# A change to a kernel

A Trainium2 kernel in raw Bass. Each change is traced through the code before it is run; then its result is given, and at the end why.

## The inputs

From the reference program:

~~~python
D_MODEL = 1024
BATCH = 1
SEQ = 512
DEPTH = 2
N_A = (DEPTH + 1) // 2
N_B = DEPTH - N_A
GLA_HEADS = 4
QK_DIM = D_MODEL // 2
V_DIM = D_MODEL
DK = QK_DIM // GLA_HEADS
DV = V_DIM // GLA_HEADS
GATE_RANK = 16
GATE_NORMALIZER = 16.0
CHUNK = 64
A_IN_DIM = 2 * QK_DIM + V_DIM + GATE_RANK + V_DIM
SB_HEADS = 16
SB_HEAD_DIM = D_MODEL // SB_HEADS
SB_DIM = SB_HEADS * SB_HEAD_DIM
Q_BLOCK = 128
N_GROUPS = 4
EXPERTS_PER_GROUP = 4
N_EXPERTS = N_GROUPS * EXPERTS_PER_GROUP
TOP_K = 2
D_EXPERT = D_MODEL // 2
RMS_EPS = 1e-6
kernel_name = "yoco_gla_stickbreaking_hmoe"
_drawn_inputs = setup_inputs
def setup_inputs(seed: int = 0) -> dict:
    key = jax.random.key(seed)
    ks = iter(jax.random.split(key, 32))
    f32 = jnp.float32
    def nrm(shape, scale):
        return jax.random.normal(next(ks), shape, f32) * scale
    def gain(shape):
        return 1.0 + 0.01 * jax.random.normal(next(ks), shape, f32)
    D = D_MODEL
    return {
        "x": jax.random.normal(next(ks), (BATCH, SEQ, D), f32),
        "a_norm": gain((N_A, D)),
        "a_w_in": nrm((N_A, D, A_IN_DIM), D ** -0.5),
        "a_w_gk2": nrm((N_A, GATE_RANK, QK_DIM), GATE_RANK ** -0.5),
        "a_b_gk2": nrm((N_A, QK_DIM), 0.01),
        "a_o_norm": gain((N_A, DV)),
        "a_w_out": nrm((N_A, V_DIM, D), V_DIM ** -0.5),
        "kv_norm": gain((D,)),
        "w_kv": nrm((D, 2 * SB_DIM), D ** -0.5),
        "b_norm": gain((N_B, D)),
        "b_w_q": nrm((N_B, D, SB_DIM), D ** -0.5),
        "b_w_out": nrm((N_B, SB_DIM, D), SB_DIM ** -0.5),
        "m_norm": gain((DEPTH, D)),
        "m_w_group": nrm((DEPTH, D, N_GROUPS), D ** -0.5),
        "m_b_group": nrm((DEPTH, N_GROUPS), 0.01),
        "m_w_expert": nrm((DEPTH, D, N_EXPERTS), D ** -0.5),
        "m_b_expert": nrm((DEPTH, N_EXPERTS), 0.01),
        "m_w_gate": nrm((DEPTH, N_EXPERTS, D, D_EXPERT), D ** -0.5),
        "m_w_up": nrm((DEPTH, N_EXPERTS, D, D_EXPERT), D ** -0.5),
        "m_w_down": nrm((DEPTH, N_EXPERTS, D_EXPERT, D), D_EXPERT ** -0.5),
        "final_norm": gain((D,)),
    }
def setup_inputs(seed=0):
    import zlib
    import numpy as np
    out = dict(_drawn_inputs(seed))
    spreads = {}
    factors = {'a_b_gk2': 3.748,
     'kv_norm': 4.57,
     'b_norm': 7.94,
     'm_b_group': 2.79,
     'm_b_expert': 3.998,
     'final_norm': 5.898}
    for name, (base, spread) in spreads.items():
        noise = np.random.default_rng([zlib.crc32(name.encode()), seed]).standard_normal(out[name].shape)
        drawn = base * np.exp(spread * noise) if base else spread * noise
        out[name] = __import__('jax').numpy.asarray(drawn.astype(out[name].dtype))
    for name, factor in factors.items():
        out[name] = (out[name] * factor).astype(out[name].dtype)
    return out
~~~

## The kernel

This version passes the check below. Parts that the changes do not touch are left out, as marked.

~~~python
from contextlib import ExitStack
import concourse.bass as bass
import numpy as np
from concourse import mybir
F32 = mybir.dt.float32
F32R = mybir.dt.float32r
BF16 = mybir.dt.bfloat16
I32 = mybir.dt.int32
U32 = mybir.dt.uint32
ALU = mybir.AluOpType
ACT = mybir.ActivationFunctionType
AX = mybir.AxisListType
P = 128
D = 1024
T = 512
NT = T // P
KT = D // P
# ... lines 18 to 24 left out
NCH = T // CHUNK
SH, SD = 16, 64
PAIRS = SH // 2
ZW = [T - P * i for i in range(NT)]
ZA, ZB, ZG = slice(0, 2 * T), slice(2 * T, 3 * T), slice(3 * T, 5 * T)
ZPARTS = [ZA, ZB, ZG]
ZC = 5 * T // 2
# ... lines 32 to 35 left out
CAP = 96
# ... lines 37 to 42 left out
STEPS_OVER = (T - 1) // CAP
XG = 4
STEPS = 4
BK = 4
BN = 512
# ... lines 48 to 62 left out
def trunk(nc, x, a_norm, a_w_in, a_w_gk2, a_b_gk2, a_o_norm, a_w_out, kv_norm, w_kv, b_norm, b_w_q,
          b_w_out, m_norm, m_w_group, m_b_group, m_w_expert, m_b_expert, m_w_gate, m_w_up, m_w_down,
          final_norm, out):
    with ExitStack() as ctx:
# ... lines 67 to 70 left out
        rows = nc.dram_tensor("normed_rows", [T, D], F32).ap()
# ... lines 72 to 76 left out
        xn = sb("xn", [P, NT, D])
        with nc.sbuf_tensor("xT_f", [P, 4, BW], F32) as xT_f:
            pass
        xT_hi = sb("xT_hi", [P, KT, T], F32R)
        xT_lo = sb("xT_lo", [P, KT, T], F32R)
# ... lines 82 to 92 left out
        with nc.sbuf_tensor("pad_r", [P, 14336 + DV], F32R) as pad_r:
# ... lines 94 to 96 left out
        pad = sb("pad", [P, 14336 + DV])
# ... lines 98 to 101 left out
        before = sb("before", [P, P], BF16)
# ... lines 103 to 122 left out
        over = sb("over", [1, MAX_OVER + 1], I32)
        def region(start, width):
            return pad[:, start:start + width]
        raw_slots = [raw[:, s, :] for s in range(RAW)]
        hi_slots, lo_slots = ([w[:, s, :] for s in range(SPLIT)] for w in (w_hi, w_lo))
        pair_slots = [t[:, 2 * n:2 * n + 2, :] for t in (raw, w_f, xT_f) for n in range(2)]
        pair_slots.append(xn[:, :, :].rearrange("p (b i) n -> p b (i n)", b=2))
        for layer in range(LAYERS):
            hi_slots.append(pad_r[:, 4096 * layer:4096 * layer + BW])
            lo_slots.append(pad_r[:, 4096 * layer + BW:4096 * layer + 2 * BW])
        qT = region(0, 2048).rearrange("p (h t) -> p h t", h=GH)
        kT = region(2048, 2048).rearrange("p (h t) -> p h t", h=GH)
        kinv = region(4096, 2048).rearrange("p (h t) -> p h t", h=GH)
        gate = region(6144, 2048).rearrange("p (h t) -> p h t", h=GH)
        lrT = pad[0:RANK, 4096:4096 + T]
        wgk2 = pad[0:RANK, 4096 + T:4096 + 2 * T]
        v = region(8192, 4096).rearrange("p (i n) -> p i n", i=NT)
        states = [region(n, 1024).rearrange("p (h e) -> p h e", h=GH) for n in (12288, 13312, 2048, 3072)]
        reset = region(12288, T)
        onorm = region(14336, DV)
        sg = raw[:, 2:4, :].rearrange("p s n -> p (s n)").rearrange("p (i n) -> p i n", i=NT)
        cum = xn[:, 0:2, :].rearrange("p a (b t) -> p (a b) t", b=2)
        kT1 = region(0, 4096).rearrange("p (q t) -> p q t", q=KT)
        qT1 = region(4096, 4096).rearrange("p (q t) -> p q t", q=KT)
# ... lines 147 to 152 stand in the diff
        xg = pad[0:CAP, 3072:3072 + D]
        sil2, hid2, y2 = region(4096, 3 * P), region(4608, 3 * P), region(5120, 6 * P)
        xe = [s_f[:, ZC * n:ZC * n + KT * CAP].rearrange("p (k c) -> p k c", k=KT) for n in range(2)]
        he = [s_f[:, n:n + BK * CAP].rearrange("p (k c) -> p k c", k=BK) for n in (ZC + KT * CAP, KT * CAP)]
        sil = pad[0:CAP, 4096:4096 + F]
        hid = pad[0:CAP, 4608:4608 + F]
        y_sb = pad[0:CAP, 8192:8192 + D]
        over_raw = region(9728, BW)
        last_rows = pad[0:CAP, 11776:11776 + T]
        ht_over = [pad_r[:, 12288 + n * BK * CAP:12288 + (n + 1) * BK * CAP].rearrange("p (k c) -> p k c", k=BK) for n in (0, 1)]
        y_rows = [xn[:, i, :] for i in range(NT)] + [region(D * i, D) for i in range(NT)]
        rstd_row = region(12800, T)
        xg_hi, xg_lo = (t[:, 0:KT * CAP].rearrange("p (k c) -> p k c", k=KT) for t in (s_hi, s_lo))
        lr_hi, lr_lo = (t[:, 0:KT * RANK].rearrange("p (k c) -> p k c", k=KT) for t in (s_hi, s_lo))
        diag = region(13312 + P, NT * P).rearrange("p (i t) -> p i t", i=NT)
        gain_rows = pad[0:5 * KT, 13312:13312 + P]
        free = [6144]
        def scratch(*shape):
            n = int(np.prod(shape))
            free[0] += n
            t = region(free[0] - n, n)
# ... lines 174 to 176 left out
        lg = region(13312, NT * NR).rearrange("p (i e) -> p i e", i=NT)
        beats = region(13312 + NT * NR, 4 * NT * NR)
# ... lines 179 to 199 left out
        hT = [region(9216 + D * n, D) for n in range(2)]
# ... lines 201 to 214 left out
        A = sems("gains_loaded small_loaded hi_done act_chain ssq_done rs_first xT_hi_done panel_out lr_hi_done first_hi bc_out "
                 "gate_ln gate_exp ktok_out half_squared o_squared xn_scaled router_exp z_exp z_ln "
                 "weights_done oT_hi_done hT_out router_loaded rows_stored")
        V = sems("lo_done first_lo dve_chain gains_out qk_out lr_ready ms_ready diag_ready xn_ready xT_lo_done h_half gates_in "
                 "gate_abs gate_cum q_dec k_inv gate_toend k_toend att_out state_done og_ready r_ready hT_half "
                 "group_diff second_diff sel_ready places_ready tokens_ready quads_ready pos_ready last_list combined rstd_ready z_abs L_done L_lo_done oT_lo_done")
        M = sems("gains_tr bc_done blk_used xT_tr lr_done gates_done ktok_tr att_done upd_done inter_done out_half hT_tr logits_done "
                 "ranks_done lists_done last_tr last_done z_half za_done zb_done zg_done sums_done av_done")
        G = sems("consts pool_chain masked sg_ready L_hi_done La_lo_done gain_loaded zeroed over_ended")
# ... lines 224 to 226 left out
        E = expert_sems("first", "x_loaded1 x_loaded2 x_loaded3 x_in h_in")
# ... lines 228 to 237 left out
        ve, se, te, ge = nc.vector, nc.scalar, nc.tensor, nc.gpsimd
# ... lines 239 to 289 left out
        LAST = 4 + E_BLOCKS * (NE - 2)
        Y_STORES = 2
        def out_banks(j, half):
            return ps[:, 4 + 2 * (j % 2) + half, :]
        def h_halves(layer, j, half):
            return 2 * NT * layer + 2 * j + half + 1
        def by_group(t):
            return t.rearrange("p (g c) -> p g c", g=GROUPS)
        def out_halves(layer, j, half):
            at = 2 * half + j if layer == 0 and j < 2 else 2 * j + half
            return 2 * (NT - 1) * layer + at + 1
        def panel_banks(p):
            return slice(4 * (p % 2), 4 * (p % 2) + 4)
        def z_of(q, part):
            first = (0, 1024, 2560)[2 * q % 3] if part == 0 else 2048 if part == 1 else (0, 1024, 2560)[(2 * q + 1) % 3]
            return psf[:, first:first + (T if part == 1 else 2 * T)]
        def block_of(part, r, i):
            first = {0: T * r, 1: T * r, 2: 2 * P * r, 3: T * r + 3 * P}[i]
            return slice(first, first + ZW[i])
# ... lines 309 to 316 stand in the diff
        BY_PE = (1, 2, 3)
        def added(layer, i, k):
            ends = [2 if t in BY_PE else 3 for t in range(NT)]
            return sum(ends) * layer + sum(ends[:i]) + (min(k, 1) if i in BY_PE else k) + 1
        def last_banks(layer, i):
            first = D * i if layer else D * min(i, 1)
            return psf[:, first:first + D]
        XT = [0, NT, None, 2 * NT]
        def tile_banks(turn, i):
            first = D * (i % 2) + (0 if turn == 1 else 2048)
            return psf[:, first:first + D]
        def tile_of(t, i):
            return t[:, :, P * i:P * (i + 1)]
        def wait_h(eng, event, i):
            if event == 0:
                eng.wait_ge(x_loaded[i], 16)
            else:
                eng.wait_ge(V["combined"], added(event // 2 - 1, i, 2))
        def over_loop(eng, layer, tile):
# ... lines 336 to 343 left out
        def _(sp):
# ... lines 345 to 406 left out
            for i in range(NT):
# ... lines 408 to 411 left out
                sp.dma_start(out[0, i * P:(i + 1) * P, :], xn[:, i, :]).then_inc(out_stored, 16)
            sp.wait_ge(out_stored, 16 * NT)
        @block.scalar
        def _(act):
            def split(c):
                act.wait_ge(*raw_of(c))
                if used_before_split(c):
                    act.wait_ge(M["blk_used"], used_before_split(c))
                hi, raw_block = hi_slots[split_slot(c)], raw_slots[raw_slot(c)]
                if gain_of(c) is None:
                    se.copy(hi, raw_block).then_inc(A["hi_done"], 1)
                    return
                for kk in range(BK):
                    n, cols = KT * gain_of(c) + BK * (c % 2) + kk, slice(BN * kk, BN * (kk + 1))
                    ins = se.activation(hi[:, cols], raw_block[:, cols], ACT.Copy, scale=gainT[:, n:n + 1])
                    if c == 0 and kk < BK - 1:
                        ins.then_inc(A["first_hi"], 1)
                ins.then_inc(A["hi_done"], 1)
# ... lines 430 to 443 left out
            def rsqrt_first(first, last):
                norms[0] += 1
                act.wait_ge(V["ms_ready"], norms[0])
                se.activation(y1[:, first:last], ms[:, first:last], ACT.Ln).then_inc(A["act_chain"], 1)
                act.wait_ge(A["act_chain"], norms[0])
                se.activation(y0[:, first:last], y1[:, first:last], ACT.Exp, scale=-0.5).then_inc(A["rs_first"], 1)
            def out_tiles(layer):
                def squares(j, first, last, n):
                    act.wait_ge(V["h_half"], h_halves(layer, j, last // BN - 1))
                    se.activation(xn[:, j, first:last], h[:, j, first:last], ACT.Square,
# ... lines 454 to 459 left out
                def rows_out(j):
                    act.dma_start(rows[j * P:(j + 1) * P, :], xn[:, j, :]).then_inc(A["rows_stored"], 16)
# ... lines 462 to 474 left out
                se.activation(xn[:, j, :], xn[:, j, :], ACT.Copy, scale=rstd[:, j:NT]).then_inc(A["xn_scaled"], 1)
# ... lines 476 to 478 left out
                se.activation(gd, gd, ACT.Exp).then_inc(A["router_exp"], 1)
                act.wait_ge(V["second_diff"], layer + 1)
                se.activation(ex, dd, ACT.Exp).then_inc(A["router_exp"], 1)
            def squares_of(event, i):
                wait_h(act, event, i)
                junk = {0: xn[:, i, :], 2: y_rows[2 * i], 4: region(4096 + D * i, D)}[event]
                se.activation(junk, h[:, i, :], ACT.Square, accum_out=ss[:, i:i + 1]).then_inc(A["ssq_done"], 1)
            def norm_squares(event, first=0, last=NT):
                for i in range(first, last):
                    squares_of(event, i)
                rsqrt_first(first, last)
# ... lines 490 to 492 left out
            def rstd_row_out(event):
                act.wait_ge(M["bc_done"], event // 2 + 1)
                se.activation(rstd_row, ps[:, 6, :], ACT.Copy, scale=-1.0).then_inc(A["bc_out"], 1)
            def panel_out_tokens(p, last_block, dst, func=ACT.Copy):
                act.wait_ge(M["blk_used"], last_block + 1)
                for i in range(NT):
                    ins = se.activation(dst[:, i, :], ps[:, 4 * (p % 2) + i, :], func, scale=rstd[:, i:i + 1])
# ... lines 500 to 519 left out
            se.activation(cum, cum, ACT.Exp, scale=-1.0).then_inc(A["gate_ln"], 1)
            act.wait_ge(A["gate_ln"], 1)
            se.activation(cum, cum, ACT.Ln, bias=1.0).then_inc(A["gate_ln"], 1)
            split(4)
            act.wait_ge(V["gate_cum"], GH)
            se.activation(gate, cum, ACT.Exp, scale=1.0 / GATE_NORM).then_inc(A["gate_exp"], 1)
            se.activation(kinv, cum, ACT.Exp, scale=-1.0 / GATE_NORM).then_inc(A["gate_exp"], 1)
            split(5)
            act.wait_ge(V["gate_toend"], 1)
            se.activation(gate, gate, ACT.Exp, scale=1.0 / GATE_NORM).then_inc(A["gate_exp"], 1)
# ... lines 530 to 542 left out
            def o_squares(i):
                act.wait_ge(M["inter_done"], 2 * i + 1)
                o = o_of(i)
                if i < NT - 1:
                    se.copy(xn[:, i, :], o)
# ... lines 548 to 587 left out
            def y_out_of_parts(i, used, g=0, stored=None):
                act.wait_ge(M["blk_used"], number(used, g))
                if stored is not None:
# ... lines 591 to 594 left out
            def experts(layer):
# ... lines 596 to 628 left out
                if layer + 1 < LAYERS:
                    split((layer + 1) * L_BLOCKS)
                    split((layer + 1) * L_BLOCKS + 1)
                act.wait_ge(M["blk_used"], B + NE * E_BLOCKS)
                act.wait_ge(G["over_ended"], layer + 1)
                y_out(E, I + NE - 1)
                act.wait_ge(E["y_stored"], 16 * Y_STORES * (NE - 1) * (layer + 1))
            out_tiles(0)
            experts(0)
            B = L_BLOCKS
            se.preload_act_table_set(LN_EXP)
            split(B + 2)
            for i in range(NT):
                tile_hi(3, i)
                squares_of(2, i)
            rsqrt_first(0, NT)
            rstd_row_out(2)
            split(B + 3)
            panel_out_tokens(8, B + 1, v[:, :, 0:BN])
# ... lines 648 to 661 stand in the diff
                act.wait_ge(M["sums_done"], 3 * q + (2, 1, 3)[part])
                se.activation(wt[:, ZPARTS[part]], z_of(q, part), ACT.Exp).then_inc(A["weights_done"], 1)
            def oT_hi(q):
                act.wait_ge(M["av_done"], q + 1)
                se.copy(xT_hi[:, q, :], ps[:, 7, :]).then_inc(A["oT_hi_done"], 1)
# ... lines 667 to 672 stand in the diff
                    z_exp(q + 1, 0)
                    z_ln(q + 1, 0)
                weights(q, 1)
                weights(q, 0)
                if q:
                    oT_hi(q - 1)
                weights(q, 2)
                if more:
                    for part in (1, 2):
                        z_exp(q + 1, part)
                        z_ln(q + 1, part)
            oT_hi(PAIRS - 1)
            split(B + 14)
            split(B + 15)
            out_tiles(1)
            experts(1)
            se.preload_act_table_set(LN_EXP)
            norm_squares(4, 0, 2)
            norm_squares(4, 2, NT)
            act.wait_ge(V["rstd_ready"], LAYERS + 2)
            act.wait_ge(V["xn_ready"], NT * LAYERS + 2)
            se.activation(xn[:, 2, :], xn[:, 2, :], ACT.Copy, scale=rstd[:, 2:3]).then_inc(A["xn_scaled"], 1)
        @block.vector
        def _(dve):
            link = Chain(dve, V["dve_chain"])
            def split(c):
                if c:
                    dve.wait_ge(A["hi_done"], splits(c))
                lo, hi, raw_block = lo_slots[split_slot(c)], hi_slots[split_slot(c)], raw_slots[raw_slot(c)]
                if gain_of(c) is None:
                    ve.tensor_tensor(lo, raw_block, hi, ALU.subtract).then_inc(V["lo_done"], 1)
                    return
                for kk in range(BK):
                    n, cols = KT * gain_of(c) + BK * (c % 2) + kk, slice(BN * kk, BN * (kk + 1))
                    if c == 0:
                        dve.wait_ge(*((A["first_hi"], kk + 1) if kk < BK - 1 else (A["hi_done"], 1)))
                    ins = ve.scalar_tensor_tensor(lo[:, cols], raw_block[:, cols], gainT[:, n:n + 1], hi[:, cols],
                                                  ALU.mult, ALU.subtract)
                    if c == 0 and kk < BK - 1:
                        ins.then_inc(V["first_lo"], 1)
                ins.then_inc(V["lo_done"], 1)
            norms = [0]
            def refine(first, last, final=0):
                norms[0] += 1
                dve.wait_ge(A["rs_first"], norms[0])
                a, b, m, o = (t[:, first:last] for t in (y0, y1, ms, rstd))
# ... lines 719 to 726 left out
            def mean_square(event, first, last):
                dve.wait_ge(A["ssq_done"], NT * (event // 2) + last)
                ve.tensor_scalar(ms[:, first:last], ss[:, first:last], 1.0 / D, EPS, ALU.mult, ALU.add).then_inc(V["ms_ready"], 1)
# ... lines 730 to 735 left out
            def normed(use, tiles=range(NT)):
                dve.wait_ge(G["gain_loaded"], 16 * (use + 1))
                for i in tiles:
                    ve.scalar_tensor_tensor(xn[:, i, :], h[:, i, :], rstd[:, i:i + 1], gain[:, :],
                                            ALU.mult, ALU.mult).then_inc(V["xn_ready"], 1)
            def tile_lo(turn, i):
                dve.wait_ge(A["xT_hi_done"], XT[turn] + i + 1)
                ve.tensor_tensor(tile_of(xT_lo, i), tile_banks(turn, i).rearrange("p (k t) -> p k t", k=KT), tile_of(xT_hi, i),
                                 ALU.subtract).then_inc(V["xT_lo_done"], 1)
            def panel_out_features(p, last_block, dst, scale=1.0):
                dve.wait_ge(M["blk_used"], last_block + 1)
                dve.wait_ge(A["bc_out"], 1 if p < 8 else 2)
                ve.scalar_tensor_tensor(dst, ps[:, panel_banks(p), :], scale,
                                        rstd_row.unsqueeze(1).broadcast_to([P, NT, T]),
                                        ALU.mult, ALU.mult).then_inc(V["qk_out"], 1)
# ... lines 751 to 755 left out
            def out_tiles(layer):
# ... lines 757 to 769 left out
                def times_gain(half):
                    cols = slice(half * BN, (half + 1) * BN)
                    return ve.tensor_tensor(xn[:, j, cols], h[:, j, cols], gain[:, cols], ALU.mult)
# ... lines 773 to 807 left out
            ve.tensor_tensor(lr_lo, lr_raw[:, :, :], lr_hi, ALU.subtract).then_inc(V["lr_ready"], 1)
# ... lines 809 to 823 left out
            link(ve.scalar_tensor_tensor(gate, gate, 0.0, cum, ALU.min, ALU.subtract))
# ... lines 825 to 827 left out
            panel_out_features(2, 3, qT, DK ** -0.5)
            dve.wait_ge(A["gate_exp"], 1)
            dve.wait_ge(V["qk_out"], 1)
# ... lines 831 to 836 left out
            ve.tensor_tensor(gate_c, cum_c[:, :, CHUNK - 1:CHUNK].broadcast_to([P, GH * NCH, CHUNK]), cum_c,
                             ALU.subtract).then_inc(V["gate_toend"], 1)
# ... lines 839 to 841 left out
            panel_out_features(3, 5, kT)
            dve.wait_ge(V["qk_out"], 2)
# ... lines 844 to 875 left out
            def gated(i):
                refine(GH * i, GH * (i + 1))
                dve.wait_ge(G["sg_ready"], 1)
                for j in range(GH):
                    o = xn[:, i, DV * j:DV * (j + 1)]
# ... lines 881 to 905 left out
            def x_lo(S, i):
                for f in (0, 1):
                    dve.wait_ge(S["x_hi"], 2 * i + (f + 1))
                    ve.tensor_tensor(xg_lo[:, 4 * f:4 * f + 4, :],
                                     ps[:, 4 + f, 0:4 * CAP].rearrange("p (k c) -> p k c", k=4),
                                     xg_hi[:, 4 * f:4 * f + 4, :], ALU.subtract).then_inc(S["x_lo"], 1)
# ... lines 912 to 940 left out
            def h_lo(S, i, out, hi):
                dve.wait_ge(S["h_hi"], i + 1)
                ve.tensor_tensor(out, ps[:, 6, 0:BK * CAP].rearrange("p (k c) -> p k c", k=BK), hi,
                                 ALU.subtract).then_inc(S["h_lo"], 1)
            def experts(layer):
# ... lines 946 to 949 left out
                def step(i, s, turn, n, between=lambda: None, behind=lambda: None):
                    if s is not None:
# ... lines 952 to 968 left out
                def tile(j):
                    dve.wait_ge(S["turn"], j + 1)
                    x_lo(S, j)
                    for b in range(6):
                        dve.wait_ge(W["hi"], 6 * j + (b + 1))
                        ve.tensor_tensor(lo_slots[b % SPLIT], over_raw, hi_slots[b % SPLIT],
                                         ALU.subtract).then_inc(W["lo"], 1)
# ... lines 976 to 988 left out
            def tokens_in(bank, first, width):
                link(ve.tensor_copy(token_f[:, 0:width], ps[0:CAP, bank, width:2 * width]))
                tt(token[:, first:first + width], ps[0:CAP, bank, 0:width], token_f[:, 0:width], ALU.add).then_inc(V["tokens_ready"], 1)
# ... lines 992 to 996 left out
            def router(layer):
# ... lines 998 to 1005 left out
                link(tt(margin, row_sum, col_sum, ALU.subtract))
# ... lines 1007 to 1029 left out
                tt(gd, lg[:, :, 0:NG], over4(gm, NG), ALU.subtract).then_inc(V["group_diff"], 1)
                link(red(m12.rearrange("p k i -> p (k i)"), mm, AX.X, ALU.add))
                tt(dd, m12[:, 1, :], m12[:, 0, :], ALU.subtract).then_inc(V["second_diff"], 1)
                dve.wait_ge(M["lists_done"], 3 * layer + 1)
                tokens_in(4, 0, NE)
            def overflow_places(layer):
# ... lines 1036 to 1046 left out
                link(tt(ovbase, ovend, ovn, ALU.subtract),
# ... lines 1048 to 1052 left out
                link(stt(base_k, base_k, float(NE - 1), e_k, ALU.add, ALU.subtract))
# ... lines 1054 to 1102 left out
            combine(0, 0)
            combine(0, 1, (0, 1))
            tile_lo(3, 0)
            combine(0, 1, (2,))
            combine(0, 2)
            tile_lo(3, 1)
            combine(0, 3)
            for i in (2, 3):
                tile_lo(3, i)
            split(B + 2)
            norm_scale(2)
            diagonals()
            for n in range(3, 8):
                split(B + n)
            panel_out_features(10, B + 5, kT1[:, 0:4, :])
            split(B + 8)
            split(B + 9)
            panel_out_features(11, B + 7, kT1[:, 4:8, :])
            split(B + 10)
# ... lines 1122 to 1141 stand in the diff
            def late_parts(q):
                z_abs(q, 1)
# ... lines 1144 to 1153 stand in the diff
                    z_abs(q + 1, 0)
                log_om(q, 2)
                L_lo_part(q, 2)
                if q + 1 < PAIRS:
                    log_om(q + 1, 0)
                if q:
                    oT_lo(q - 1)
                if q + 1 < PAIRS:
                    late_parts(q + 1)
            oT_lo(PAIRS - 1)
            split(B + 14)
            split(B + 15)
            out_tiles(1)
            router(1)
            experts(1)
            def final_rows(i, factor=True):
                if factor:
                    normed(2, [i])
                else:
                    ve.tensor_tensor(xn[:, i, :], h[:, i, :], gain[:, :], ALU.mult).then_inc(V["xn_ready"], 1)
# ... lines 1174 to 1187 left out
        def _(pe):
# ... lines 1189 to 1205 left out
            def dense_first(p, c, turn, event, first, between, between_half, behind=lambda i: None):
# ... lines 1207 to 1213 left out
                    for kk in range(BK):
                        k, s = BK * n + kk, split_slot(c + n)
                        if by_quarters:
                            pe.wait_ge(*((V["first_lo"], kk + 1) if kk < BK - 1 else (V["lo_done"], 1)))
                        part, wide = slice(P * j, P * (j + 1)), slice(BN * kk, BN * (kk + 1))
                        ins = three(ps[:, 4 * (p % 2) + j, :], xT_hi[:, k, part], xT_lo[:, k, part],
                                    hi_slots[s][:, wide], lo_slots[s][:, wide], start=k == 0, stop=k == KT - 1)
                    if j == NT - 1:
                        ins.then_inc(M["blk_used"], 1)
                transposed_tile(turn, event, 0)
                first()
                for j in range(NT):
                    if j == NT - 1:
                        pe.wait_ge(V["xT_lo_done"], XT[turn] + NT)
                        between()
                    half(j, 0)
                    if j < NT - 1:
                        transposed_tile(turn, event, j + 1)
                        behind(j + 1)
# ... lines 1233 to 1240 stand in the diff
                        for j in range(4):
                            part = slice(P * j, P * (j + 1))
                            wide = slice(BN * kk, BN * (kk + 1))
                            cols = slice(BN * kk + P * j, BN * kk + P * (j + 1))
                            o = ps[:, 4 * (p % 2) + j, :]
                            s = split_slot(c + n)
                            if feature_major:
                                ops = hi_slots[s][:, cols], lo_slots[s][:, cols], xT_hi[:, k, :], xT_lo[:, k, :]
                            else:
                                ops = xT_hi[:, k, part], xT_lo[:, k, part], hi_slots[s][:, wide], lo_slots[s][:, wide]
                            ins = three(o, *ops, start=k == 0, stop=k == KT - 1)
                    ins.then_inc(M["blk_used"], 1)
            def gains_transposed():
                pe.wait_ge(A["gains_loaded"], 16 * 5)
                te.transpose(ps[:, 7, 0:5 * KT], gain_rows, ident[0:5 * KT, 0:5 * KT]).then_inc(M["gains_tr"], 1)
            pe.wait_ge(G["consts"], 1)
            def gate_input(k):
                if k == 0:
                    pe.wait_ge(V["lr_ready"], 2)
# ... lines 1260 to 1266 left out
            def token_factors():
                pe.wait_ge(G["consts"], 2)
# ... lines 1269 to 1275 left out
            dense(2, 2, True)
            pe.wait_ge(V["gates_in"], GH)
            dense(3, 4, True)
            pe.wait_ge(V["qk_out"], 1)
            dense(4, 6, False)
            pe.wait_ge(V["qk_out"], 2)
            dense(5, 8, False)
            pe.wait_ge(A["panel_out"], 2)
            dense(6, 10, False)
# ... lines 1285 to 1316 left out
            def within(i):
                if i == 0:
                    pe.wait_ge(V["att_out"], NT + 1)
                pe.wait_ge(G["masked"], 2 * i + 2)
# ... lines 1321 to 1335 left out
            def og_transposed(i):
# ... lines 1337 to 1339 left out
                for k in range(KT):
                    ins = te.transpose(tile_banks(1, i)[:, P * k:P * (k + 1)], xn[:, i, P * k:P * (k + 1)], ident[:, :])
# ... lines 1342 to 1461 left out
            def experts(layer):
# ... lines 1463 to 1472 left out
                def up(i, p, m, g=0, reuse=True):
# ... lines 1474 to 1476 left out
                    for kind in (0, 1):
                        for n in (0, 1):
# ... lines 1479 to 1483 left out
                            def w_block(k, parts, part):
                                first = BN * (k % BK)
                                return w[:, :, first + BN // parts * part:first + BN // parts * (part + 1)]
# ... lines 1487 to 1489 left out
                def down(i, p, m, g=0):
# ... lines 1491 to 1497 left out
                    def w_block(k, parts, part):
                        first = D * (k % 2) + D // parts * part
                        return w[:, k // 2, first:first + D // parts]
# ... lines 1501 to 1503 left out
                def down_by_token(i, p):
# ... lines 1505 to 1508 left out
                    for k in range(BK):
                        for n in range(2):
                            first = D * (k % 2) + BN * n
                            ins = te.matmul(ps[0:CAP, 2 + n, :], he[1][:, k, :], w[:, k // 2, first:first + BN],
# ... lines 1513 to 1591 left out
                for j in range(NT):
                    ins = te.matmul(o, ones_b[:, :], sel_b[:, j, :], start=j == 0, stop=j == NT - 1)
                ins.then_inc(M["ranks_done"], 1)
                kept_warm(1)
                lists(2 * layer + 1, 4, NE)
            out_proj(0)
            router(0)
            experts(0)
            B = L_BLOCKS
            def last_behind(i):
                if i + 1 < NT:
                    last_to_tokens(0, (i + 1,))
            last_to_tokens(0, (0, 1))
            dense_first(8, B, 3, 2, lambda: None, lambda: None, lambda: rstd_row_sums(2), last_behind)
            pe.wait_ge(A["bc_out"], 2)
            dense(9, B + 2, False)
            pe.wait_ge(A["panel_out"], 5)
            dense(10, B + 4, True)
            pe.wait_ge(A["panel_out"], 6)
# ... lines 1611 to 1618 stand in the diff
                return te.matmul(z_of(q, part)[:, a + first:a + min(last, ZW[i])], kT1[rows, q, P * i:P * (i + 1)],
                                 qT1[rows, q, P * i + first:min(P * i + last, T)], start=start, stop=True,
                                 skip_group_check=True)
            def mask(q, i, r):
                a = block_of(PART_OF[i], r, i).start
                return te.matmul(z_of(q, PART_OF[i])[:, a:a + P], ident_b[:, :], neg_mask[:, :], start=False, stop=True,
                                 skip_group_check=True)
            def early_scores(q):
                if q >= 2:
                    pe.wait_ge(A["weights_done"], 3 * (q - 2) + 3)
                score(q, 0, 1)
                score(q, 1, 1)
                score(q, 0, 3, start=False)
                score(q, 1, 3, start=False)
                for i in (1, 3):
                    for r in range(2):
                        ins = mask(q, i, r)
                ins.then_inc(M["za_done"], 1)
            def late_scores(q):
                if q:
                    pe.wait_ge(A["weights_done"], 3 * (q - 1) + 2)
                score(q, 0, 2).then_inc(M["z_half"], 1)
                score(q, 1, 0, 0, 2 * P)
                score(q, 0, 0, 0, 2 * P)
                pe.wait_ge(M["z_half"], q + 1)
                score(q, 1, 2, start=False)
                score(q, 0, 0, 2 * P, T, start=False)
                score(q, 1, 0, 2 * P, T, start=False)
                mask(q, 2, 0)
                mask(q, 2, 1).then_inc(M["zb_done"], 1)
                mask(q, 0, 0)
                mask(q, 0, 1).then_inc(M["zg_done"], 1)
            def add_sums(q, i, j):
                for r in range(2):
                    o = z_of(q, PART_OF[i])[:, block_of(PART_OF[i], r, i)][:, P * (j - i):ZW[i]]
                    for t in (L_hi, L_lo):
                        ins = te.matmul(o, (neg_tri if i == j else neg_one)[:, :],
# ... lines 1656 to 1665 stand in the diff
                add_sums(q, 1, 2).then_inc(M["sums_done"], 1)
                pe.wait_ge(V["L_done"], unit(q, 2))
                for j in (1, 3, 2):
                    add_sums(q, 0, j)
                pe.wait_ge(V["L_lo_done"], 2 * q + 2)
                add_sums(q, 0, 0).then_inc(M["sums_done"], 1)
            def values(q):
                pe.wait_ge(A["weights_done"], 3 * q + 3)
                if q:
                    pe.wait_ge(V["oT_lo_done"], q)
                for j in range(NT):
                    for r in range(2):
                        at = ZPARTS[PART_OF[j]].start + block_of(PART_OF[j], r, j).start
# ... lines 1679 to 1691 stand in the diff
                if q + 2 < PAIRS:
                    early_scores(q + 2)
            out_proj(1)
            router(1)
            experts(1)
            last_to_tokens(1, range(NT))
        @block.gpsimd
        def _(pool):
            link = Chain(pool, G["pool_chain"])
            gains = [m_norm[0], m_norm[1], final_norm]
            def load_gain(use):
                if use:
                    pool.wait_ge(V["xn_ready"], NT * use)
                pool.dma_start(gain[:, :], gains[use].partition_broadcast(P)).then_inc(G["gain_loaded"], 16)
            def select(dst, src, op, fill, step, channel, base=0):
                return ge.affine_select(out=dst, in_=src, compare_op=op, fill=fill, base=base,
                                        pattern=[[step, dst.shape[-1]]], channel_multiplier=channel)
            link(ge.memset(ident[:, :], 0.0))
            select(ident[:, :], ident[:, :], ALU.not_equal, 1.0, -1, 1).then_inc(G["consts"], 1)
            ge.memset(neg_one[:, :].bitcast(F32), -1.0)
            ge.memset(zeros[:, :], 0.0)
            for t, val in ((ident_b, 0.0), (neg_mask, 0.0), (before, 1.0), (ones_b, 1.0), (one16, 1.0)):
                ge.memset(t[:, :], val)
            ge.memset(neg_tri[:, :].bitcast(F32), -1.0)
            ge.memset(parity[:, :], 0.0)
            link(ge.memset(reset, 1.0))
            link(ge.memset(parity[0:SD, 0:1], 1.0))
            link(ge.memset(parity[SD:P, 1:2], 1.0))
# ... lines 1720 to 1723 left out
            ge.memset(reset.rearrange("p (c t) -> p c t", t=CHUNK)[:, :, 0:1], 0.0)
            for t, step, base, channel in ((place[:, 0, :], -1, 0, 0), (place[:, 1, :], -1, 1, 0), (caps[:, :], CAP, CAP, 0),
                                           (index[:, :], 1, 0, 0), (token_id[:, 0, :], 0, 0, 1),
                                           (token_id[:, 1, 0:NT], P, 0, 0), (token_id[:, 1, NT:2 * NT], P, 0, 0)):
                last = ge.iota(t, pattern=[[step, t.shape[-1]]], base=base, channel_multiplier=channel,
                               allow_small_or_imprecise_dtypes=True)
            last.then_inc(G["consts"], 1)
# ... lines 1731 to 1733 left out
            with pool.Fori(0, MAX_OVER + 1) as i:
                pool.dma_start(table[bass.ds((i + NE - 1) * CAP, CAP), :].rearrange("p (r n) -> p r n", n=256),
                               zero_row).then_inc(G["zeroed"], 16)
            for i in range(NT):
                pool.wait_ge(V["att_out"], i + 1 + i // 2)
                att = kinv[:, i, :].rearrange("p (a q) -> p a q", q=P)
                ge.affine_select(out=att, in_=att, compare_op=ALU.is_ge, fill=0.0, base=0,
                                 pattern=[[0, GH], [1, P]], channel_multiplier=-1).then_inc(G["masked"], 1)
                pool.wait_ge(G["masked"], 2 * i + 1)
                ge.memset(att[0:CHUNK, :, CHUNK:P], 0.0).then_inc(G["masked"], 1)
            pool.wait_ge(A["panel_out"], 4)
            sg3 = sg.rearrange("p i (j e) -> p (i j) e", e=DV)
            ge.tensor_tensor(sg3, sg3, onorm.unsqueeze(1).broadcast_to([P, NT * GH, DV]), ALU.mult).then_inc(G["sg_ready"], 1)
            def experts(layer):
# ... lines 1748 to 1756 left out
                def column_copy(S, tile, slot):
                    ge.tensor_copy(token_now[:, slot:slot + 1], token[:, bass.ds(tile, 1)]).then_inc(S["column"], 1)
# ... lines 1759 to 1773 left out
                for i in range(1, NE):
# ... lines 1775 to 1777 left out
                    first = (i - 1) * CAP
                    pool.dma_start(table[bass.ds(first, HALF), :].rearrange("t (n c) -> n t c", n=2),
                                   y2[:, 0:D // 2]).then_inc(E["y_stored"], 16)
                    pool.dma_start(table[bass.ds(first + HALF, REST), :].rearrange("t (n c) -> n t c", n=4),
                                   y2[:, D // 2:D - 2 * P]).then_inc(E["y_stored"], 16)
                pool.wait_ge(E["x_in"], I + NE)
                pool.wait_ge(G["zeroed"], 16 * (MAX_OVER + 1))
                S = O[layer]
                def tile(j):
                    column_copy(S, j + NE, 0)
                    pool.wait_ge(S["column"], j + 1)
                    pool.sem_inc(S["column_seen"], 1)
                    gather(S, token_now[:, 0:1])
                    pool.wait_ge(S["y_out"], j + 1)
                    pool.sem_inc(S["out_seen"], 1)
                    store(S, (j + NE) * CAP)
                    pool.wait_ge(S["y_stored"], 16 * j + 16)
                    pool.sem_inc(S["turn"], 1)
                pool.sem_inc(S["turn"], 1)
                over_loop(pool, layer, tile)
                pool.sem_inc(G["over_ended"], 1)
                pool.wait_ge(E["y_stored"], 16 * Y_STORES * (NE - 1) * (layer + 1))
                for n, (i, k) in enumerate(COMBINE):
                    pool.indirect_dma_start(out=y_rows[n], out_offset=None, in_=table,
                                            in_offset=bass.IndirectOffsetOnAxis(ap=pos[:, k, i:i + 1], axis=0)).then_inc(E[f"x_loaded{i}"], 16)
            experts(0)
            def L_hi_part(q, part):
                pool.wait_ge(V["L_done"], unit(q, part))
# ... lines 1806 to 1815 stand in the diff
                L_hi_part(q, 0)
                La_lo_part(q)
                L_hi_part(q, 1)
            L_hi_part(PAIRS - 1, 2)
            pool.wait_ge(V["L_lo_done"], 2 * PAIRS)
            load_gain(1)
            experts(1)
_INS = ["x", "a_norm", "a_w_in", "a_w_gk2", "a_b_gk2", "a_o_norm", "a_w_out", "kv_norm", "w_kv", "b_norm",
        "b_w_q", "b_w_out", "m_norm", "m_w_group", "m_b_group", "m_w_expert", "m_b_expert", "m_w_gate",
        "m_w_up", "m_w_down", "final_norm"]
def kernel(**inputs):
    import numpy as np
    import concourse.bacc as bacc
    from concourse.bass_utils import run_bass_kernel_spmd
    nc = bacc.Bacc("TRN2", target_bir_lowering=False, num_devices=1)
    arrays, args = {}, []
    for name in _INS:
        a = np.ascontiguousarray(inputs[name])
        arrays[f"in_{name}"] = a
        args.append(nc.dram_tensor(f"in_{name}", a.shape, mybir.dt.from_np(a.dtype), kind="ExternalInput").ap())
    args.append(nc.dram_tensor("out_h", [1, T, D], F32, kind="ExternalOutput").ap())
    trunk(nc, *args)
    return run_bass_kernel_spmd(nc, [arrays], core_ids=[0]).results[0]["out_h"]
~~~

## The check

Each version is built for the chip and then run in the instruction-level simulator with its race detector on. The run must end, and the outputs must be finite and agree with the reference within bounds. A version can fail by a data race, a semaphore race, a deadlock, NaN or inf, wrong values, a read of memory that it has not written, or a refusal by the build. The simulator fills memory that was never written with NaN and refuses most reads of bytes that still belong to an earlier tile.

## Change 1, to the kernel above

~~~diff
--- before.py
+++ after.py
@@ -147,6 +147,7 @@
         rawf = raw[:, 0:2, :].rearrange("p s n -> p (s n)")
         wt = rawf[:, 0:5 * T]
         zt = [rawf[:, 5 * T:7 * T], rawf[:, 7 * T:8 * T], gain[:, :]]
+        zt_first = xn[:, 0, :]
         L_hi = [pad_r[:, 12288:12288 + 4 * T], s_hi[:, 0:T], xn_r[:, 4 * T:6 * T]]
         L_lo = [xn_r[:, 0:4 * T], s_lo[:, 0:T], xn_r[:, 6 * T:8 * T]]
         xq = region(0, XG * 3 * P * 2).rearrange("p (b n) -> p b n", b=XG)
@@ -309,8 +310,11 @@
         PART_OF = [2, 0, 1, 0]
         def unit(q, part):
             return 3 * q + part + 1
+        def zt_of(q, part):
+            return zt_first if (q, part) == (0, 0) else zt[part]
         def L_of(t, q, part):
-            return t[0][:, 2 * T * (q % 2):2 * T * (q % 2) + 2 * T] if part == 0 else t[part]
+            first = 2 * T * ((q + (t is L_hi)) % 2)
+            return t[0][:, first:first + 2 * T] if part == 0 else t[part]
         def o_of(i):
             return psf[:, 2048 + 1024 * (i % 2):3072 + 1024 * (i % 2)]
         COMBINE = [(i, k) for i in range(NT) for k in range(2)]
@@ -648,14 +652,14 @@
             split(B + 4)
             split(B + 5)
             panel_out_tokens(9, B + 3, v[:, :, BN:2 * BN])
-            for n in range(6, 14):
+            for n in range(6, 13):
                 split(B + n)
             def z_exp(q, part):
                 act.wait_ge(V["z_abs"], unit(q, part))
-                se.activation(zt[part], zt[part], ACT.Exp, scale=-1.0).then_inc(A["z_exp"], 1)
+                se.activation(zt_of(q, part), zt_of(q, part), ACT.Exp, scale=-1.0).then_inc(A["z_exp"], 1)
             def z_ln(q, part):
                 act.wait_ge(A["z_exp"], unit(q, part))
-                se.activation(zt[part], zt[part], ACT.Ln, bias=1.0).then_inc(A["z_ln"], 1)
+                se.activation(zt_of(q, part), zt_of(q, part), ACT.Ln, bias=1.0).then_inc(A["z_ln"], 1)
             def weights(q, part):
                 if part == 1 and q:
                     act.wait_ge(M["av_done"], q)
@@ -667,6 +671,8 @@
             for part in range(3):
                 z_exp(0, part)
                 z_ln(0, part)
+                if part == 0:
+                    split(B + 13)
             for q in range(PAIRS):
                 more = q + 1 < PAIRS
                 if more:
@@ -1122,20 +1128,18 @@
             split(B + 11)
             panel_out_features(12, B + 9, qT1[:, 0:4, :], SD ** -0.5)
             split(B + 12)
-            panel_out_features(13, B + 11, qT1[:, 4:8, :], SD ** -0.5)
-            split(B + 13)
             def z_abs(q, part):
                 dve.wait_ge(M[("za_done", "zb_done", "zg_done")[part]], q + 1)
                 if q:
                     dve.wait_ge(*((G["La_lo_done"], q), (V["L_lo_done"], 2 * q - 1), (V["L_lo_done"], 2 * q))[part])
-                ve.tensor_scalar(zt[part].bitcast(I32), z_of(q, part).bitcast(I32), 0x7FFFFFFF, None,
+                ve.tensor_scalar(zt_of(q, part).bitcast(I32), z_of(q, part).bitcast(I32), 0x7FFFFFFF, None,
                                  ALU.bitwise_and).then_inc(V["z_abs"], 1)
             def log_om(q, part):
                 dve.wait_ge(A["z_ln"], unit(q, part))
-                ve.scalar_tensor_tensor(zt[part], z_of(q, part), 0.0, zt[part], ALU.max, ALU.add).then_inc(V["L_done"], 1)
+                ve.scalar_tensor_tensor(zt_of(q, part), z_of(q, part), 0.0, zt_of(q, part), ALU.max, ALU.add).then_inc(V["L_done"], 1)
             def L_lo_part(q, part):
                 dve.wait_ge(G["L_hi_done"], unit(q, part))
-                ve.tensor_tensor(L_of(L_lo, q, part), zt[part], L_of(L_hi, q, part), ALU.subtract).then_inc(V["L_lo_done"], 1)
+                ve.tensor_tensor(L_of(L_lo, q, part), zt_of(q, part), L_of(L_hi, q, part), ALU.subtract).then_inc(V["L_lo_done"], 1)
             def oT_lo(q):
                 dve.wait_ge(A["oT_hi_done"], q + 1)
                 ve.tensor_tensor(xT_lo[:, q, :], ps[:, 7, :], xT_hi[:, q, :], ALU.subtract).then_inc(V["oT_lo_done"], 1)
@@ -1144,10 +1148,12 @@
                 z_abs(q, 2)
                 log_om(q, 1)
                 L_lo_part(q, 1)
+            z_abs(0, 0)
+            log_om(0, 0)
+            panel_out_features(13, B + 11, qT1[:, 4:8, :], SD ** -0.5)
+            split(B + 13)
             router_weights(1)
             dve.wait_ge(V["lo_done"], splits(B + 13))
-            z_abs(0, 0)
-            log_om(0, 0)
             late_parts(0)
             for q in range(PAIRS):
                 if q + 1 < PAIRS:
@@ -1233,8 +1239,10 @@
                     else:
                         between_half()
                     half(j, 1)
-            def dense(p, c, feature_major):
+            def dense(p, c, feature_major, middle=lambda: None):
                 for n in (0, 1):
+                    if n:
+                        middle()
                     pe.wait_ge(V["lo_done"], splits(c + n))
                     for kk in range(BK):
                         k = BK * n + kk
@@ -1611,8 +1619,6 @@
             dense(11, B + 6, True)
             pe.wait_ge(V["qk_out"], 3)
             dense(12, B + 8, True)
-            pe.wait_ge(V["qk_out"], 4)
-            dense(13, B + 10, True)
             def score(q, r, i, first=0, last=T, start=True):
                 rows, part = slice(SD * r, SD * (r + 1)), PART_OF[i]
                 a = block_of(part, r, i).start
@@ -1656,10 +1662,11 @@
                                         L_of(t, q, PART_OF[j])[:, block_of(PART_OF[j], r, j)],
                                         start=False, stop=True, skip_group_check=True)
                 return ins
-            def sums(q):
+            def early_sums(q):
                 pe.wait_ge(G["La_lo_done"], q + 1)
                 for i, j in ((1, 1), (3, 3), (1, 3)):
                     add_sums(q, i, j)
+            def late_sums(q):
                 pe.wait_ge(V["L_lo_done"], 2 * q + 1)
                 add_sums(q, 2, 2)
                 add_sums(q, 2, 3).then_inc(M["sums_done"], 1)
@@ -1679,13 +1686,19 @@
                         ins = te.matmul(ps[SD * r:SD * (r + 1), 7, P * j:T], v[:, j, P * q + SD * r:P * q + SD * (r + 1)],
                                         wt[:, at:at + ZW[j]], start=j == 0, stop=j == NT - 1, skip_group_check=True)
                 ins.then_inc(M["av_done"], 1)
-            pe.wait_ge(V["qk_out"], 5)
-            early_scores(0)
+            def first_scores():
+                pe.wait_ge(V["qk_out"], 5)
+                early_scores(0)
+            pe.wait_ge(V["qk_out"], 4)
+            dense(13, B + 10, True, first_scores)
+            early_sums(0)
             pe.wait_ge(V["qk_out"], 6)
             late_scores(0)
             early_scores(1)
             for q in range(PAIRS):
-                sums(q)
+                if q:
+                    early_sums(q)
+                late_sums(q)
                 if q + 1 < PAIRS:
                     late_scores(q + 1)
                 values(q)
@@ -1806,10 +1819,10 @@
                 pairs_done = q if part == 1 else q if part == 2 else q - 1
                 if pairs_done > 0:
                     pool.wait_ge(M["sums_done"], 3 * pairs_done)
-                ge.tensor_copy(L_of(L_hi, q, part), zt[part]).then_inc(G["L_hi_done"], 1)
+                ge.tensor_copy(L_of(L_hi, q, part), zt_of(q, part)).then_inc(G["L_hi_done"], 1)
             def La_lo_part(q):
                 pool.wait_ge(G["L_hi_done"], unit(q, 0))
-                ge.tensor_tensor(L_of(L_lo, q, 0), zt[0], L_of(L_hi, q, 0), ALU.subtract).then_inc(G["La_lo_done"], 1)
+                ge.tensor_tensor(L_of(L_lo, q, 0), zt_of(q, 0), L_of(L_hi, q, 0), ALU.subtract).then_inc(G["La_lo_done"], 1)
             for q in range(PAIRS):
                 if q:
                     L_hi_part(q - 1, 2)
~~~

### Trace

1. The hunks, in order.
- `zt_first = xn[:, 0, :]` is a new view of xn columns 0 to 1023.
- `zt_of` selects it for (0, 0). `L_of` flips the parity of the half used by `L_hi[0]` only.
- ACT: splits B+6 to B+12, then `z_exp(0,0)`, `z_ln(0,0)`, then `split(B+13)`. Operands become `zt_of`.
- DVE: `z_abs(0,0)` and `log_om(0,0)` move ahead of `panel_out_features(13)`, `split(B+13)` and `router_weights(1)`.
- PE: `dense` gets a `middle` hook. Panel 13 runs `first_scores` between its two blocks, and `sums` is cut into `early_sums` and `late_sums`, with `early_sums(0)` ahead of `late_scores(0)`.
- Pool: `L_hi_part` and `La_lo_part` read `zt_of`.

2. Counts of `qk_out`. Panels 2, 3, 10, 11, 12 and 13 give 1 to 6. `first_scores` waits for 5, which is panel 12. Panel 12 wrote `qT1[:, 0:4, :]` from banks 0-3, so the banks are drained and `qT1[:, 0]` is present. Panels 10 and 11 wrote kT1 under counts 3 and 4. `early_scores(0)` reads only index q=0 of both, so all its operands exist.

3. Do the scores disturb panel 13's open accumulation? `z_of(0,0)` has `2*0 % 3 = 0`, hence psf 0:1024, banks 0 and 1. Panel 13 uses `4*(13 % 2)`, banks 4-7, with `start=k == 0` only in its first block. The Trainium skill's PSUM page limits a first matmul's clearing to its own bank and quadrants, so the partial sums in 4-7 survive. Within the scores, r=0 writes bank 0 and r=1 writes bank 1, since `block_of` starts at `T * r`. Different row tiles therefore stay in different banks. Closed.

4. Is there a cycle among the engines?
- PE block B+10 needs lo_done of B+10 and `qk_out` 4, both earlier on DVE. It then increments `blk_used` inside the n loop, before `middle`.
- `middle` needs `qk_out` 5. DVE produces it after `split(B+11)` and before `split(B+12)`, waiting only for `blk_used` of B+9.
- PE increments `za_done` to 1. Its second block needs lo_done of B+11, already issued by DVE.
- DVE `split(B+12)` needs ACT's hi of B+12. Its slot condition is left out; even if it names B+10 or B+11, those blocks need nothing from `split(B+12)`.
- DVE `z_abs(0,0)` gives z_abs 1. ACT runs exp and ln, giving z_ln 1. DVE `log_om(0,0)` gives L_done 1.
- ACT `split(B+13)` follows, and at worst waits for panel 13's blocks. DVE panel 13 waits for `blk_used` of B+11, then its own `split(B+13)` waits for hi_done.
- Pool sees L_done 1, writes hi and then lo, and gives `La_lo_done` 1. PE's `early_sums(0)` passes, then waits for `qk_out` 6, which DVE produces independently of the sums.
No edge returns to its start.

5. Semaphore values. `unit(0,0)=1`, and DVE still issues part 0, then 1, then 2 for q=0. ACT's z_exp and z_ln follow the same order. `sums_done` gets three increments per q, all inside `late_sums`: after `(2,3)`, after `(1,2)`, and after the last sum. `weights` waits for 3q + (2,1,3), so part 1 takes the first, as before. `early_sums` runs once per q: q=0 before the loop, q=1..7 under `if q`. `late_scores(1)` still follows `late_sums(0)`.

6. Does zt_first collide with L_lo? `L_lo[0]` is `xn_r[:, 0:4 * T]`. For q=0, `(0 + False) % 2 = 0` gives columns 0:1024. If xn_r is the alias of xn (its definition is left out), that is zt_first exactly. `La_lo_part(0)` then writes over its own input, element onto the same element and width. A Pool core serves its own 16 partitions, and the pattern is identical, so each element is read before its result replaces it. The other reader, the hi copy, is ahead through `L_hi_done >= unit(q, 0)`. `log_om(0,0)` is ahead through L_done. No later reader wants the old value: `zt_of(1,0)` is `zt[0]`. Closed.

7. Who held xn row block 0 before DVE's `z_abs(0,0)`? `combine(0, i)` on DVE consumed `y_rows`, and ACT's `squares_of(2, 0)` wrote `y_rows[0]` as junk. The latter precedes `rsqrt_first` on ACT's queue, and DVE's `norm_scale(2)` is presumably behind `rs_first`; its body is left out. Independently, DVE `split(B+12)` waits for hi_done increments that ACT makes after that work, and ACT's queue is strict FIFO. Earlier PE reads precede za_done, since matmuls complete in program order.

8. Why the temporary could not be `zt[0]`: it lies at rawf 5T:7T, inside raw slot 1. The new view keeps q=0 out of raw while `split(B+13)` is outstanding. `zt[1]`, also in raw slot 1, is first written in `late_parts(0)`, after DVE's split and `wait_ge(V["lo_done"], splits(B+13))`. That split had waited for hi_done, so ACT's raw read is over too. `z_abs(1,0)` is later still. `wt` is written by ACT only after `sums_done`, which needs `L_lo_done` from DVE after that split. Closed.

9. Does early L_hi overwrite rstd_row? `rstd_row` is region 12800:13312, read by panel 13 after L_done reaches 1. `L_of(L_hi, 0, 0)` has `(0+1) % 2 = 1`: start 12288 + 1024 = 13312, up to 14336. That is disjoint from 12800:13312. Without the flip it would have raced. q=1 takes 12288:13312, but only after L_done 4, and `log_om(1,0)` is behind panel 13 on DVE. Closed by the `(t is L_hi)` term.

10. What else lives in 13312:14336, `states[1]` of the first layer apart? `diag` is 13440:13952, read by PE for `bc_done`; `bc_out` 2 depends on that and DVE waited for it at panel 10, so L_done follows it. `gain_rows` belongs to the start. `lg` and `beats` belong to the router, layer 1 of which comes after the loop. `router_weights(1)` used to precede this L_hi write and now may overlap it and follows the xn write; its body is left out, so its buffers cannot be tested.

11. Reuse with the flipped parity. A middle trip, q=4: L_hi half 1, last used by q=2. Pool waits for `sums_done >= 3*3`, pairs 0..2 finished. Last trip, q=7: half 0, used by q=5, waits for 18. Both L_hi readers and writers go through `L_of`, where `t` is the list itself, so the identity test agrees in `add_sums`, `L_hi_part`, `L_lo_part` and `La_lo_part`.

12. PSUM accesses after the scores. `early_sums(0)` writes banks 0 and 1 after `log_om(0,0)` read them, ordered by L_done, the Pool chain and La_lo_done. DVE meanwhile reads banks 4-7 for panel 13. `late_scores(0)` uses banks 4 and 2-3, and `early_scores(1)` uses 5-6, both after `qk_out` 6. No bank meets two engines.

13. Weighing. Every printed dependency closes. The riskiest new access is Pool's L_hi write for q=0 while DVE still reads rstd_row; `first = 2 * T * ((q + (t is L_hi)) % 2)` separates them. The in-place lo subtraction is exact in its overlap. What remains is the unseen body of `router_weights`. The forecast is a pass.

Verdict before the run: it passes the check (chance of passing: 84 in 100).

### Result

The version passed the check. It also gave the right result on a Trainium2 chip.

## Why change 1 passed

A near version failed with a data race:

~~~text
RaceCondition: Single-core race (core 0)
READ(pad) without proper synchronization with prior op WRITE(pad_r) which is Pool instruction #137, but this READ is only synchronized with Pool instructions through #52.
Prior Instruction I-7766 :  PL TensorCopy wait:S[L_done]>=1 out=[dt.float32r@pad_r_set+12288:[[14592, 128], [1, 1024]]] in=[dt.float32@pad_set+13312:[[14592, 128], [1, 1024]]]  update:S[L_hi_done]++1
[cut]
~~~

From that version to this one:

~~~diff
--- before.py
+++ after.py
@@ -148,5 +148,5 @@
         wt = rawf[:, 0:5 * T]
         zt = [rawf[:, 5 * T:7 * T], rawf[:, 7 * T:8 * T], gain[:, :]]
-        zt_first = region(12288 + 2 * T, 2 * T)
+        zt_first = xn[:, 0, :]
         L_hi = [pad_r[:, 12288:12288 + 4 * T], s_hi[:, 0:T], xn_r[:, 4 * T:6 * T]]
         L_lo = [xn_r[:, 0:4 * T], s_lo[:, 0:T], xn_r[:, 6 * T:8 * T]]
@@ -314,5 +314,6 @@
             return zt_first if (q, part) == (0, 0) else zt[part]
         def L_of(t, q, part):
-            return t[0][:, 2 * T * (q % 2):2 * T * (q % 2) + 2 * T] if part == 0 else t[part]
+            first = 2 * T * ((q + (t is L_hi)) % 2)
+            return t[0][:, first:first + 2 * T] if part == 0 else t[part]
         def o_of(i):
             return psf[:, 2048 + 1024 * (i % 2):3072 + 1024 * (i % 2)]
~~~

The place most easily broken is Pool's first high-part copy. Change 1 issues `z_abs(0, 0)` and `log_om(0, 0)` before `panel_out_features(13, ...)`. `L_done` therefore reaches 1 while that DVE instruction may still be reading `rstd_row`, which is `region(12800, T)`, columns 12800 to 13312.

In the near version `L_of(L_hi, 0, 0)` took half 0. The message prints the Pool TensorCopy with `wait:S[L_done]>=1`, writing `pad_r` from 12288 for 1024 columns, an overlap of 512 columns with `rstd_row`. The read it rejects is of `pad` and has no Pool ordering beyond #52. The message cuts the reader's name; panel 13 is the likely one. Before the change, panel 13 stood ahead of `log_om(0, 0)` on DVE, so `L_done` covered it.

Now `first = 2 * T * ((q + (t is L_hi)) % 2)` sends the write to 13312:14336. Half 0 is first written for q=1, after `L_done` 4, which follows panel 13.

The flip needs the other hunk. The near version's `zt_first` was that same 13312:14336, so the copy would have overwritten its source before `La_lo_part(0)` reads it (not run). With `zt_first = xn[:, 0, :]` the source survives until the low part is formed. These rules come from the code and the message.

The trace in hindsight. Step 9 decided it: it names panel 13's read of `rstd_row`, computes the new start 13312, and says the write would have raced without the flip; the near run supports this, its reader being only likely.

Step 4 is false in "waiting only for `blk_used` of B+9": `panel_out_features` also waits `bc_out` for 2 at panel 12. Panel 10 had already waited for that value, so no cycle arises.

Steps 4, 6, 7 and 10 leaned on left-out lines: slot conditions, the `xn_r` definition, `norm_scale` and `router_weights`. The pass settles, for the simulator, step 10's doubt about `router_weights(1)` overlapping the early writes, and step 4's doubt about slots. The separate chip run gave the right result.

To carry over. When a producer is moved ahead of another instruction on its queue, list the buffers that instruction still reads and compare their columns with every write that the producer's semaphore now releases on other engines. If such a write is moved to another half, check that its source does not lie there.
